# A change to a kernel

A Trainium2 kernel in raw Bass. Each change is traced through the code before it is run; then its result is given, and at the end why.

## The inputs

From the reference program:

~~~python
D_MODEL = 1024
BATCH = 1
SEQ = 256
DEPTH = 2
N_MIXERS = 2
GRID_W = 64
Q_BLOCK = 128
EPS = 1e-6
A_HEAD_DIM = 64
A_N_HEADS = D_MODEL // (2 * A_HEAD_DIM)
A_ROT = A_HEAD_DIM // 4
ROPE_THETA_1D = 500000.0
B_HEAD_DIM = 128
B_N_HEADS = D_MODEL // B_HEAD_DIM
B_N_KV = max(1, B_N_HEADS // 4)
B_GROUP = B_N_HEADS // B_N_KV
ROPE_THETA_AXIAL = 10000.0
D_FF = -(-8 * D_MODEL // (3 * 256)) * 256
N_A_LAYERS = (DEPTH + 1) // 2
N_B_LAYERS = DEPTH // 2
DEPTH_2 = 1
GMLP_WIDTH = 768
GMLP_GROUPS = 4
GMLP_GROUP_DIM = GMLP_WIDTH // GMLP_GROUPS
GMLP_CHUNK = 128
HEAD_DIM = 64
HEADS_PER_GROUP = 4
DILATED_GROUPS = ((128, 1), (512, 4), (2048, 16))
N_ATTN_GROUPS = 3
N_ATTN_HEADS = N_ATTN_GROUPS * HEADS_PER_GROUP
ATTN_WIDTH = N_ATTN_HEADS * HEAD_DIM
ATTN_OUT_WIDTH = HEADS_PER_GROUP * HEAD_DIM
ATTN_BLOCK = 128
ROPE_THETA = 500000.0
ROT_DIM = HEAD_DIM // 4
N_BRANCHES = 2
IN_WIDTH = 2 * GMLP_WIDTH + 3 * ATTN_WIDTH + N_BRANCHES * D_MODEL
D_FF_2 = 2816
def setup_inputs(seed=0):
    out = dict(first_inputs(seed))
    for name, value in second_inputs(seed + 1).items():
        if name != "x":
            out[name + "_2"] = value
    return out
def setup_inputs(seed=0):
    import zlib
    import numpy as np
    out = dict(_drawn_inputs(seed))
    spreads = {}
    factors = {'ada_b': 2.785,
     'norm1_g': 8.0,
     'norm2_g': 5.829,
     'a_lam_q1': 3.585,
     'a_lam_k1': 8.0,
     'a_lam_q2': 8.0,
     'a_subln_g': 8.0,
     'b_qnorm_g': 8.0,
     'b_knorm_g': 8.0,
     'mix_norm_g_2': 4.736,
     'gmlp_norm_g_2': 8.0,
     'ffn_norm_g_2': 10.926,
     'conv_b_2': 31.464,
     'final_norm_g_2': 8.064}
    for name, (base, spread) in spreads.items():
        noise = np.random.default_rng([zlib.crc32(name.encode()), seed]).standard_normal(out[name].shape)
        drawn = base * np.exp(spread * noise) if base else spread * noise
        out[name] = __import__('jax').numpy.asarray(drawn.astype(out[name].dtype))
    for name, factor in factors.items():
        out[name] = (out[name] * factor).astype(out[name].dtype)
    return out
~~~

## The kernel

This version passes the check below. Parts that the changes do not touch are left out, as marked.

~~~python
import math
from contextlib import ExitStack
import numpy as np
import concourse.bass as bass
from concourse import mybir
F32 = mybir.dt.float32
F32R = mybir.dt.float32r
I32 = mybir.dt.int32
ALU = mybir.AluOpType
ACT = mybir.ActivationFunctionType
AX = mybir.AxisListType
P = 128
D = 1024
S = 256
T = S // P
KD = D // P
FF = 2816
KF = FF // P
CH = 512
HC = CH // 2
# ... lines 21 to 28 left out
QKV_A, WO_A, IN_0, OUT_0, QKV_B, WO_B, IN_1, OUT_1 = 0, 24, 32, 76, 98, 110, 118, 162
# ... lines 30 to 34 left out
VECTORS = 12
def fold_table():
    after = dict(zip(range(16, 34), (6, 8, 9, 11, 12, 14, 15, 16, 18, 19, 20, 22, 23, 24, 26, 27, 28, 29)))
# ... lines 38 to 40 left out
    after.update(dict(zip(range(72, 80), (88, 89, 91, 92, 93, 94, 96, 97))))
    after.update(dict(zip(range(80, 88), (98, 99, 104, 105, 114, 115, 116, 117))))
    after.update({88 + n: 130 + 3 * n for n in range(8)})
# ... lines 44 to 51 stand in the diff
CHUNKS_B = (2, 0, 1)
K_STEP_B, K_SCALE_STEP_B = 3, 5
SKEW = 4
# ... lines 55 to 60 left out
HALF = D // 2
# ... lines 62 to 65 left out
def first_steps(steps, n):
    return {step: index for step, index in steps.items() if index < n}
def at(const, turn=None, per=0):
    return const if turn is None else const + turn * per
def cols(start, turn, per, size):
    first = start if turn is None else start + turn * per
    return slice(first, first + size)
def program(nc, x_in, c_in, ada_w, ada_b, norm1_g, norm2_g, a_w_qkv, a_w_o, lq1, lk1, lq2, lk2,
# ... lines 74 to 77 left out
    with ctx:
        def sem(name):
            return ctx.enter_context(nc.semaphore(name))
        def sb(name, shape, dt=F32):
            return ctx.enter_context(nc.sbuf_tensor(name, shape, dt))
        raw = sb("raw", [P, RAW, 2, CH])
        ada = sb("ada", [P, ADA_SLOTS, 2, CH])
        w_hi = sb("w_hi", [P, SPL, 2, CH], F32R)
        w_lo = sb("w_lo", [P, SPL, 2, CH], F32R)
        h_hi = sb("h_hi", [P, KD, S], F32R)
        h_lo = sb("h_lo", [P, KD, S], F32R)
        x = sb("x", [P, T, D])
        ident = sb("ident", [P, P])
        ones = sb("ones", [P, P])
        vecs = sb("vecs", [P, 237])
        cond = sb("cond", [P, KD])
        half = sb("half", [P, 20])
        mod = sb("mod", [P, 8 * VECTORS])
        gains = sb("gains", [P, KD])
        stat = sb("stat", [P, 188])
        ada_acc = sb("ada_acc", [P, 2, CH])
        gate_row = sb("gate_row", [P, D])
# ... lines 100 to 108 left out
        def at_u(name, shape, first, dt=F32):
            return nc.alloc_sbuf_tensor_at(name, shape, dt, offset=u_base + 4 * first)
        def at_p(name, shape, first, dt=F32):
            return nc.alloc_sbuf_tensor_at(name, shape, dt, offset=p_base + 4 * first)
        u_hi = at_u("u_hi", [P, KF, S], 0, F32R)
        u_lo = at_u("u_lo", [P, KF, S], KF * S, F32R)
        qkT = at_u("qkT", [P, 16, S], 0)
        prob_a = at_u("prob_a", [P, 2, 2, T, S], 4096)
        rope_t = at_u("rope_t", [P, T, 32, 16], 4096)
        wgt = at_u("wgt", [P, 2, T, S], 6144)
        wgtT = at_u("wgtT", [P, 2, T, S], 7168)
        att = at_u("att", [P, T, D], 8192)
        swap_b = at_u("swap_b", [P, T, 10, P], 2560)
        prob_b = at_u("prob_b", [P, 2, T, S], 5120)
        probT_b = at_u("probT_b", [P, 2, T, S], 6144)
        rope_b_sb = at_u("rope_b_sb", [P, T, 2, P], 7168)
        gain_b = at_u("gain_b", [P, 2, P], 7680)
        table_b = at_u("table_b", [P, T, 2, 2, P], 7936)
        turned = at_u("turned", [P, T, 8, P], 8960)
        mask_sb = at_u("mask_sb", [P, 1152], 3072)
        prob_c = at_u("prob_c", [P, 2, 1152], 4224)
# ... lines 130 to 135 stand in the diff
        square_d = at_p("square_d", [P, 4, P], 2048)
        square_a = at_p("square_a", [P, T, 10, P], 2560)
        hf = at_p("hf", [P, KD, S], 2048)
        xs = at_p("xs", [P, T, D], 2048)
        res = at_p("res", [P, 2 * T, CH], 4096)
        act_s = at_p("act_s", [P, 2, T, HC], 6144)
        act_u = at_p("act_u", [P, 2, T, HC], 7168)
        av = at_p("av", [P, 2, T, CH], 6144)
# ... lines 144 to 150 stand in the diff
        freq_row = at_p("freq_row", [P, 8], 11392)
        pos_i = at_p("pos_i", [P, T], 11400, I32)
        pos_f = at_p("pos_f", [P, T], 11408)
        ang = at_p("ang", [P, T, 8], 11416)
        ang_n = at_p("ang_n", [P, T, 2, 8], 11432)
        ang_r = at_p("ang_r", [P, T, 2, 8], 11464)
        c_rows = at_p("c_rows", [KD, P], 11504)
        merged = at_p("merged", [P, T, D], 0)
        merged_b = at_p("merged_b", [P, 2 * T, CH], W2_COLS)
        bank = [ctx.enter_context(nc.psum_tensor(f"bank{n}", [P, CH], F32)) for n in range(8)]
# ... lines 161 to 169 left out
        ada_done = sem("ada_done")
        table_ok = sem("table_ok")
        ada_red = sem("ada_red")
        ada_col = sem("ada_col")
# ... lines 174 to 190 left out
        hf_ok = sem("hf_ok")
        h_hi_ok, h_lo_ok = sem("h_hi_ok"), sem("h_lo_ok")
# ... lines 193 to 199 stand in the diff
        u_hi_ok, u_lo_ok = sem("u_hi_ok"), sem("u_lo_ok")
        av_ok, av_t, conv_ok, gelu_ok, cu_ok, c_hi, c_lo = (
# ... lines 202 to 228 left out
        def _(sp):
# ... lines 230 to 236 left out
            def load_wide(m, w, u, c0, turn=None, n=CH, per=2 * CH):
                slot_free(m, turn)
                src = w.rearrange("(k p) n -> p k n", p=P)[:, 2 * u:2 * u + 2, cols(c0, turn, per, n)]
                sp.dma_start(raw[:, m % RAW], src).then_inc(raw_in[m % RAW], 32)
            def load_pair(m, w, u, c0, turn=None):
                slot_free(m, turn)
                v = w.rearrange("(k p) n -> p k n", p=P)
                for half in range(2):
                    src = v[:, 2 * u:2 * u + 2, cols(half * FF + c0, turn, CH, HC)]
# ... lines 246 to 250 left out
            def load_ada(a):
                g, k = divmod(a, 8)
                layer, j = divmod(g, 6)
                if a >= ADA_SLOTS:
                    sp.wait_ge(ada_done, a - ADA_SLOTS + 1)
                src = ada_w[layer][k * P:(k + 1) * P, j * D:(j + 1) * D].rearrange("p (a n) -> p a n", a=2)
# ... lines 257 to 264 left out
            for m in range(8):
                load_wide(m, a_w_qkv[0], m % 4, m // 4 * CH)
            for turn in range(2):
                for j in range(LOOP):
                    load_wide(8 + j, a_w_qkv[0], j % 4, 2 * CH + j // 4 * CH, turn)
            for j in range(8):
                load_tall(WO_A + j, a_w_o[0], j)
            for m in range(2):
                load_pair(IN_0 + m, f_w_in[0], m, 0)
            for m in range(2, 4):
                load_pair(IN_0 + m, f_w_in[0], m, 0)
            for m in range(8):
                load_pair(IN_0 + 4 + m, f_w_in[0], m % 4, (1 + m // 4) * HC)
            for part in range(2):
                for turn in range(2):
                    for j in range(LOOP):
                        load_pair(IN_0 + 12 + 16 * part + j, f_w_in[0], j % 4, (3 + 4 * part + j // 4) * HC, turn)
            for j in range(8):
                load_tall(OUT_0 + j, f_w_out[0], j)
            for k in range(KF):
                if k + 8 < KF:
                    load_tall(OUT_0 + 8 + k, f_w_out[0], 8 + k)
                else:
                    m = k + 8 - KF
                    load_wide(QKV_B + m, b_w_qkv[0], m % 4, CHUNKS_B[m // 4] * CH)
            for m in range(12):
                if m < 4:
                    load_wide(QKV_B + 8 + m, b_w_qkv[0], m, CHUNKS_B[2] * CH)
                else:
                    load_tall(WO_B + m - 4, b_w_o[0], m - 4)
            for m in range(4):
                load_pair(IN_1 + m, f_w_in[1], m, 0)
            for turn in range(5):
                for j in range(LOOP):
                    load_pair(IN_1 + 4 + j, f_w_in[1], j % 4, (1 + j // 4) * HC, turn)
            for k in range(KF):
                load_tall(OUT_1 + k, f_w_out[1], k)
            for turn in range(5):
                for j in range(LOOP):
                    load_wide(IN_C + j, w_in_c[0], j % 4, j // 4 * CH, turn)
            for j in range(4):
                load_wide(IN_C + 40 + j, w_in_c[0], j, 10 * CH)
            for j in range(2):
                slot_free(TAIL_C + j)
                src = w_in_c[0].rearrange("(k p) n -> p k n", p=P)[:, 4 * j:4 * j + 4, 11 * CH:W2_COLS]
# ... lines 310 to 324 left out
            for t in range(T):
                for n in range(2):
                    sp.wait_ge(out_ok, 2 * t + n + 1)
                    sp.dma_start(out[0, t * P:(t + 1) * P, n * HALF:(n + 1) * HALF],
# ... lines 329 to 337 stand in the diff
        def _(pool):
            power = [0]
            nc.gpsimd.memset(ident[:], 0.0).then_inc(const_ok, 1)
            nc.gpsimd.memset(ones[:], 1.0).then_inc(const_ok, 1)
            nc.gpsimd.memset(half[:], -0.5).then_inc(const_ok, 1)
# ... lines 343 to 349 stand in the diff
            def inv_sqrt(first, n, width):
                nc.gpsimd.tensor_scalar(stat[:, RSTD + first:RSTD + first + n], stat[:, SS + first:SS + first + n],
                                        1.0 / width, EPS, ALU.mult, ALU.add).then_inc(pre_tmp, 1)
# ... lines 353 to 357 left out
            def norm(v):
                for t in range(T):
                    pool.wait_ge((sq0, sq1)[t], v + 1)
                    inv_sqrt(t, 1, D).then_inc(rstd_ok, 1)
            def root(r, with_y=False):
                for t in range(T):
# ... lines 364 to 367 left out
                    nc.gpsimd.tensor_scalar(first, mean, after, EPS, ALU.add, ALU.add).then_inc(pre_tmp, 1)
                    power[0] += 1
                    pool.wait_ge(pre_tmp, power[0])
                    if with_y:
                        nc.gpsimd.tensor_scalar(second, first, EPS, mean_y, ALU.mult, ALU.add).then_inc(pre_tmp, 1)
                        power[0] += 1
                        pool.wait_ge(pre_tmp, power[0])
                        nc.gpsimd.tensor_scalar(second, second, after_y, None, ALU.add).then_inc(pre_tmp, 1)
# ... lines 376 to 382 left out
            pool.wait_ge(ada_done, 12)
            side = [pool.dma_start(lam_v[:, n, :], v[0].partition_broadcast(P)) for n, v in enumerate((lq1, lk1, lq2, lk2))]
# ... lines 385 to 388 left out
            for load in side:
                load.then_inc(side_in, 16)
# ... lines 391 to 397 stand in the diff
            pool.dma_start(gain_b[:, 1, :], knorm_g[0].partition_broadcast(P)).then_inc(late_in[0], 16)
            pool.wait_ge(late_in[0], 48)
# ... lines 400 to 410 left out
            for part in range(1, 3):
                if part == 2:
                    pool.wait_ge(qk_sq0, 2)
# ... lines 414 to 419 stand in the diff
            pool.dma_start(mask_sb[:], masks).then_inc(late_in[2], 16)
            pool.dma_start(gmlp_row[:], gmlp_g[0].partition_broadcast(P)).then_inc(late_in[2], 16)
# ... lines 422 to 430 left out
        def _(act):
# ... lines 432 to 512 left out
            def take_chunk(base, done, c, b, turn=None):
                act.wait_ge(mm_done, at(base + 4 * (c + 1), turn, LOOP))
                for t in range(T):
                    last = nc.scalar.activation(proj[:, t, cols(c * CH, turn, 2 * CH, CH)], bank[2 * b + t][:], ACT.Copy)
                last.then_inc(evac, 1)
            def gate_half(n, h):
                act.wait_ge(gate_mm, 2 * n + h + 1)
                nc.scalar.activation(gate_row[:, h * CH:(h + 1) * CH], bank[7][:], ACT.Copy).then_inc(gate_ok, 1)
            def gate(n):
                gate_half(n, 0)
                gate_half(n, 1)
            act.wait_ge(const_ok, 3)
            nc.scalar.activation(stat[:, MISC + 7:MISC + 8], ones[:, 0:1], ACT.Silu)
            act.wait_ge(setup_t, 1)
            nc.scalar.activation(cond[:], bank[5][:, 0:KD], ACT.Silu).then_inc(setup, 1)
            for n, (src, first, rows, group) in enumerate((
# ... lines 529 to 532 left out
            act.dma_start(stage_v[0:96, 2, :], ada_b.rearrange("l (k p) -> (l k) p", p=P)).then_inc(vec_in, 16)
# ... lines 534 to 564 left out
            for i in range(NH + 3):
# ... lines 566 to 574 left out
                if i in (1, 2):
                    gate_half(0, i - 1)
# ... lines 577 to 590 left out
            for m in range(WO_A, IN_0 - SKEW):
                split(m + SPL)
            boundary(0, 0, IN_0, gains, mod[:, 24:32])
            def silu(base, f, c, b, turn=None):
                act.wait_ge(mm_done, at(base + 4 * (c + 1), turn, LOOP))
# ... lines 596 to 602 left out
            def feed_forward(base, f, gate_n):
                for j in range(4):
                    split(base + SPL + j)
                silu(base, f, 0, 0)
                for turn in range(5):
                    for j in range(LOOP):
                        if j % 4 == 3:
                            u_high(f, j // 4, j // 4, turn)
# ... lines 611 to 621 stand in the diff
            def take_chunk_b(n):
                act.wait_ge(mm_done, QKV_B + 4 * n + 4)
                c = CHUNKS_B[n]
                for t in range(T):
                    last = nc.scalar.activation(proj[:, t, c * CH:(c + 1) * CH], bank[n % 2 * 2 + t][:], ACT.Copy)
# ... lines 627 to 658 left out
            for m in range(8):
# ... lines 660 to 663 left out
                if m == 5:
                    gate_half(2, 0)
# ... lines 666 to 669 left out
            gate_half(2, 1)
# ... lines 671 to 701 left out
            boundary(2, 2, IN_1, gains, mod[:, 72:80])
            act.wait_ge(setup_v, 2)
            nc.scalar.activation(ang_r[:], ang_r[:], ACT.Sin).then_inc(setup, 1)
            feed_forward(IN_1, 1, 3)
# ... lines 706 to 724 left out
            def c_exp_of(i):
                act.wait_ge(c_sm, i + 1)
                for t, (first, width) in enumerate(((0, 384), (384, 768))):
# ... lines 728 to 732 left out
            def take_probT(i):
# ... lines 734 to 736 left out
                for q, (first, n) in enumerate(((0, 4), (4, 4), (8, 1))):
# ... lines 738 to 740 left out
            for m in range(16, 46):
# ... lines 742 to 746 left out
                if m - 1 in SCORE_STEPS:
                    c_exp_of(SCORE_STEPS.index(m - 1))
                if m in PROBT_STEPS:
                    take_probT(PROBT_STEPS.index(m))
# ... lines 751 to 760 left out
            for t in range(T):
                last = nc.scalar.activation(proj[:, t, 11 * CH:W2_COLS], bank[t][:, 0:HC], ACT.Copy)
# ... lines 763 to 810 left out
        def _(v_):
# ... lines 812 to 817 left out
            def low(m, turn=None):
# ... lines 819 to 824 left out
                if m in TAKE_AFTER:
                    take_vector(TAKE_AFTER[m])
# ... lines 827 to 829 left out
            def fold(a):
                g, k = divmod(a, 8)
# ... lines 832 to 848 stand in the diff
                v_.wait_ge(x_load, 16 * T)
                ve.tensor_tensor_reduce(out=xn[:, 1], in0=x[:, 1], in1=x[:, 1], scale=1.0, scalar=0.0, op0=ALU.mult,
                                        op1=ALU.add, accum_out=stat[:, SS + 1:SS + 2]).then_inc(sq1, 1)
            def scale_1(n):
# ... lines 853 to 859 stand in the diff
                def affine(kk):
                    v_.wait_ge(t_done, 4 * TURNED[v] + kk + 1)
                    for k in (2 * kk, 2 * kk + 1):
                        last = ve.tensor_scalar(hf[:, k], bank[4 + kk][:, k % 2 * S:(k % 2 + 1) * S], gain[:, k:k + 1],
                                                0.0 if shift is None else shift[:, k:k + 1], ALU.mult, ALU.add)
                    last.then_inc(hf_ok, 1)
                for kk in range(4):
# ... lines 867 to 880 left out
                        last = ve.scalar_tensor_tensor(out=out_, in0=ps, scalar=column, in1=hi, op0=ALU.mult,
                                                       op1=ALU.subtract)
# ... lines 883 to 894 stand in the diff
                else:
                    v_.wait_ge(mm_done, done)
                span = slice(n * HALF, (n + 1) * HALF)
                if gated is not None:
                    v_.wait_ge(gate_ok, 2 * gated + 2)
                    link(ve.tensor_tensor(res[:, 2 * t + n], bank[2 * n + t][:], gate_row[:, span], ALU.mult))
# ... lines 901 to 903 left out
                ve.tensor_tensor(x[:, t, span], more, x[:, t, span], ALU.add).then_inc(part_x, 1)
# ... lines 905 to 907 left out
            def part_scale(r, t):
                v_.wait_ge(root_ok, 2 * r + t + 1)
                if r != 3:
                    ve.tensor_scalar(xn[:, t, HALF:D], x[:, t, HALF:D], stat[:, ROOT + t:ROOT + t + 1], None,
                                     ALU.mult).then_inc(scaled_d, 1)
                else:
                    ve.tensor_scalar(xs[:, t, HALF:D], xn[:, t, HALF:D], stat[:, ROOT_Y + t:ROOT_Y + t + 1], None,
# ... lines 915 to 975 left out
            def minus_lambda():
                v_.wait_ge(side_in, 16 * SIDE)
                for n in range(2):
                    ins = ve.tensor_tensor_reduce(out=lam_v[:, 2 * n], in0=lam_v[:, 2 * n], in1=lam_v[:, 2 * n + 1], scale=1.0,
                                                  scalar=0.0, op0=ALU.mult, op1=ALU.add,
# ... lines 981 to 986 left out
            def angles():
                link(ve.tensor_copy(pos_f[:], pos_i[:]))
                link(ve.tensor_tensor(ang[:], pos_f[:].unsqueeze(2).to_broadcast([P, T, 8]),
                                      freq_row[:].unsqueeze(1).to_broadcast([P, T, 8]), ALU.mult))
# ... lines 991 to 993 left out
                for q, quarter in enumerate((math.pi / 2, 0.0)):
                    n, r = ang_n[:, :, q], ang_r[:, :, q]
                    link(ve.tensor_scalar(n, ang[:], 1 / TWO_PI, quarter / TWO_PI, ALU.mult, ALU.add))
                    link(ve.tensor_scalar(n, n, ROUND, None, ALU.add))
                    link(ve.tensor_scalar(n, n, ROUND, None, ALU.subtract))
                    link(ve.scalar_tensor_tensor(out=r, in0=n, scalar=-hi, in1=ang[:], op0=ALU.mult, op1=ALU.add))
                    link(ve.scalar_tensor_tensor(out=r, in0=n, scalar=-mid, in1=r, op0=ALU.mult, op1=ALU.add))
                    link(ve.scalar_tensor_tensor(out=r, in0=n, scalar=-lo, in1=r, op0=ALU.mult, op1=ALU.add))
                    link(ve.tensor_scalar(r, r, quarter, None, ALU.add))
# ... lines 1003 to 1010 left out
            operand(0, gains[:], mod[:, 0:8], then=lambda kk: low(kk + 1))
# ... lines 1012 to 1016 left out
            def rotate(first, heads, table, tmp, need):
                v_.wait_ge(evac, need)
                q = proj[:, :, first:first + heads * 64].rearrange("p t (h d) -> p t h d", d=64)[:, :, :, 0:16]
                for h in range(2):
                    for t in range(T):
                        last = ve.tensor_tensor(
                            tmp[:, t, :, 8 * h:8 * h + 8], q[:, t, :, 8 - 8 * h:16 - 8 * h],
                            table[:, t, 1, 8 * h:8 * h + 8].unsqueeze(1).to_broadcast([P, heads, 8]), ALU.mult)
                link(last)
                for t in range(T):
                    last = ve.tensor_tensor(q[:, t], q[:, t], table[:, t, 0].unsqueeze(1).to_broadcast([P, heads, 16]), ALU.mult)
                link(last)
                for t in range(T):
                    last = ve.tensor_tensor(q[:, t], q[:, t], tmp[:, t], ALU.add)
# ... lines 1031 to 1041 left out
            def scale_heads(part):
# ... lines 1043 to 1045 left out
                for t in range(T):
                    o = att[:, t, first * P:end * P].rearrange("p (h e) -> p h e", e=P)
                    r = stat[:, RSTD + 2 * first:RSTD + 2 * end].rearrange("p (h t) -> p t h", t=2)[:, t]
                    last = ve.tensor_tensor(o, o, r.unsqueeze(2).to_broadcast([P, end - first, P]), ALU.mult)
                    if part == 2:
                        last.then_inc((xn0, xn1)[t], 1)
            for i in range(NH + 4):
                if i < NH:
# ... lines 1054 to 1057 left out
                                                AX.X, ALU.max)
                    link(last)
                    ve.tensor_scalar(stat[:, NMX + 4 * i:NMX + 4 * i + 4], stat[:, MX + 4 * i:MX + 4 * i + 4], -0.125, None,
# ... lines 1061 to 1068 stand in the diff
                    r = stat[:, RDEN + 4 * h:RDEN + 4 * h + 4]
                    link(ve.reciprocal(r, stat[:, DEN + 4 * h:DEN + 4 * h + 4]))
                    link(ve.scalar_tensor_tensor(out=r[:, 2:4], in0=r[:, 2:4], scalar=neg_lam, in1=stat[:, DEN + 4 * h:DEN + 4 * h + 2],
# ... lines 1072 to 1074 left out
                    for t in range(T):
                        last = ve.scalar_tensor_tensor(out=wgt[:, h % 2, t], in0=prob_a[:, h % 2, 1, t], scalar=r[:, 2 + t:3 + t],
                                                       in1=prob_a[:, h % 2, 0, t], op0=ALU.mult, op1=ALU.add)
# ... lines 1078 to 1091 left out
            for m in range(WO_A, IN_0 - SKEW):
# ... lines 1093 to 1096 left out
            boundary(0, 0, 0, IN_0, gains, mod[:, 24:32], gated=0, before=gains_2)
            def glu(f, c, b, turn=None):
                v_.wait_ge(s_act, at(NCH_FF * f + c + 1, turn, 2))
                for t in range(T):
                    last = ve.tensor_tensor(act_u[:, b, t], bank[2 * b + t][:, HC:CH], act_s[:, b, t], ALU.mult)
                last.then_inc(u_ok, 1)
            def u_low(f, c, b, turn=None):
# ... lines 1104 to 1110 stand in the diff
                for turn in range(5):
                    for j in range(LOOP):
                        if j % 4 == 3:
                            u_low(f, j // 4, j // 4, turn)
                        low(base + 4 + SPL + j, turn)
                        if j % 4 == 3:
                            glu(f, 1 + j // 4, 1 - j // 4, turn)
                for k in range(KF - SKEW):
# ... lines 1119 to 1127 stand in the diff
            def squares_b(h0, h1):
                q = proj[:, 0, h0 * P:h1 * P].rearrange("p (h d) -> p h d", d=P)
                link(ve.tensor_tensor(square_d[:, 0:h1 - h0], q, q, ALU.mult))
                ve.tensor_reduce(stat[:, SS:SS + 20].rearrange("p (h t) -> p t h", t=2)[:, 0, h0:h1], square_d[:, 0:h1 - h0],
                                 AX.X, ALU.add).then_inc(qk_sq0, 1)
            def rotate_b(h0, h1, a):
# ... lines 1134 to 1136 left out
                for e in range(2):
                    for qq in range(2):
                        last = ve.tensor_tensor(sw[:, :, :, qq, e], q[:, :, :, qq, 1 - e],
                                                tab[:, :, qq, e].unsqueeze(2).to_broadcast([P, T, h1 - h0, 32]), ALU.mult)
# ... lines 1141 to 1145 left out
                link(ve.tensor_tensor(to, q, table_b[:, :, a, 0].unsqueeze(2).to_broadcast([P, T, h1 - h0, P]), ALU.mult))
                return ve.tensor_tensor(to, to, swap_b[:, :, h0:h1], ALU.add)
# ... lines 1148 to 1150 left out
            def scale_keys():
# ... lines 1152 to 1154 left out
                for t in range(T):
                    last = ve.tensor_tensor(k[:, t], k[:, t], r[:, t].unsqueeze(2).to_broadcast([P, 2, P]), ALU.mult)
# ... lines 1157 to 1178 left out
                ve.tensor_tensor(h_lo[:, 2 * p:2 * p + 2], bank[7][:].rearrange("p (k s) -> p k s", k=2),
                                 h_hi[:, 2 * p:2 * p + 2].bitcast(F32), ALU.subtract).then_inc(h_lo_ok, 1)
# ... lines 1181 to 1187 stand in the diff
                    v_.wait_ge(evac, 7)
                    squares_b(8, 10)
                    link(rotate_b(8, 10, 1))
# ... lines 1191 to 1198 stand in the diff
            turn(1, 1)
            low(QKV_B + SPL + 8)
# ... lines 1201 to 1234 left out
            def gains_5():
                take_vector(10)
# ... lines 1237 to 1243 stand in the diff
                last = ve.tensor_scalar(x[:, t], xn[:, t], stat[:, ROOT + t:ROOT + t + 1], None, ALU.mult)
            last.then_inc(x_ok, 1)
# ... lines 1246 to 1249 left out
            def spatial():
# ... lines 1251 to 1258 left out
                for t in range(T):
                    for g in range(4):
                        y = y_c[:, t, 192 * g:192 * g + 192]
                        ve.scalar_tensor_tensor(out=y, in0=y, scalar=vecs[:, BSP_V + g:BSP_V + g + 1],
                                                in1=proj[:, t, 192 * g:192 * g + 192], op0=ALU.add, op1=ALU.mult)
            def mask_and_max(i):
# ... lines 1265 to 1267 left out
                for t, (first, width) in enumerate(((0, P), (384, S))):
                    for g in range(3):
                        c0 = first + g * width
                        last = ve.scalar_tensor_tensor(out=prob_c[:, i % 2, c0:c0 + width], in0=bank[2 + g][:, t * S:t * S + width],
                                                       scalar=0.125, in1=mask_sb[:, c0:c0 + width], op0=ALU.mult, op1=ALU.add)
                link(last)
                for t, (first, width) in enumerate(((0, 384), (384, 768))):
# ... lines 1275 to 1290 left out
            for m in range(24, 47):
# ... lines 1292 to 1299 left out
                if m in SCORE_STEPS:
                    mask_and_max(SCORE_STEPS.index(m))
                if m in PV_STEPS:
                    head_out(PV_STEPS.index(m))
# ... lines 1304 to 1310 left out
            for t in range(T):
                for n in range(2):
                    ve.tensor_tensor(merged[:, t, n * CH:(n + 1) * CH], bank[2 * n + t][:],
                                     proj[:, t, 3840 + n * CH:3840 + (n + 1) * CH], ALU.mult)
            def merge(t, n):
# ... lines 1316 to 1320 left out
                link(ve.tensor_tensor(merged_b[:, 2 * t + n], bank[4 + 2 * n + t][:],
                                      proj[:, t, 4864 + n * CH:4864 + (n + 1) * CH], ALU.mult))
                ve.tensor_tensor(merged[:, t, span], merged[:, t, span], merged_b[:, 2 * t + n], ALU.add).then_inc(merge_ok, 1)
# ... lines 1324 to 1336 left out
            def conv(c, b, turn=None):
                v_.wait_ge(av_t, at(c + 1, turn, 2))
                a = bank[4 + b][:].rearrange("p (k s) -> p k s", k=2)
                for tap in (2, 1, 0):
                    d = 2 - tap
                    for k in range(2):
                        w = vecs[:, cols(CONV_V + KF * tap + 2 * c + k, turn, 4, 1)]
                        o = conv_t[:, b, k]
                        if tap == 2:
                            last = ve.tensor_scalar(o, a[:, k], w, vecs[:, cols(CONV_V + KF * 3 + 2 * c + k, turn, 4, 1)],
                                                    ALU.mult, ALU.add)
# ... lines 1348 to 1393 left out
        def _(pe):
            mm = nc.tensor.matmul
            def wide(m, u, b, v, turn=None, wait_operand=False):
# ... lines 1397 to 1401 left out
                for t in range(T):
                    o = bank[2 * b + t][:]
                    for k in range(2):
                        hi, lo = (h[:, 2 * u + k, t * P:(t + 1) * P] for h in (h_hi, h_lo))
                        mm(o, hi, w_hi[:, s, k], start=(u == 0 and k == 0), stop=False)
                        mm(o, hi, w_lo[:, s, k], start=False, stop=False)
                        last = mm(o, lo, w_hi[:, s, k], start=False, stop=(u == 3 and k == 1))
                last.then_inc(mm_done, 1)
            def tall(m, a_hi, a_lo, k, first, last_k, base=0, order=(0, 1), wait_zero=None):
                pe.wait_ge(lo_done, m + 1)
                s = m % SPL
                for n in order:
                    if n == 0 and wait_zero is not None:
                        pe.wait_ge(*wait_zero)
                    for t in range(T):
                        o = bank[base + 2 * n + t][:]
                        hi, lo = (h[:, k, t * P:(t + 1) * P] for h in (a_hi, a_lo))
                        mm(o, hi, w_hi[:, s, n], start=first, stop=False)
                        mm(o, hi, w_lo[:, s, n], start=False, stop=False)
                        last = mm(o, lo, w_hi[:, s, n], start=False, stop=last_k)
                last.then_inc(mm_done, 1)
            def first_wide(m0, o, src):
                for t in range(T):
                    for u in range(4):
# ... lines 1426 to 1431 left out
                        for k in range(2):
                            hi, lo = (h[:, 2 * u + k, t * P:(t + 1) * P] for h in (h_hi, h_lo))
                            mm(bank[t][:], hi, w_hi[:, s, k], start=(u == 0 and k == 0), stop=False)
                            mm(bank[t][:], hi, w_lo[:, s, k], start=False, stop=False)
                            last = mm(bank[t][:], lo, w_hi[:, s, k], start=False, stop=(u == 3 and k == 1))
                        if t == T - 1:
                            last.then_inc(mm_done, 1)
            def part_tall(m0, a_hi, a_lo, k0, count, t, n, base=0, only=False, last_k=True, wait_low=None):
                for j in range(count):
# ... lines 1441 to 1444 left out
                    out_ = bank[base + 2 * n + t][:]
                    hi, lo = (h[:, k0 + j, t * P:(t + 1) * P] for h in (a_hi, a_lo))
                    mm(out_, hi, w_hi[:, s, n], start=(only and j == 0), stop=False)
                    mm(out_, hi, w_lo[:, s, n], start=False, stop=False)
                    last = mm(out_, lo, w_hi[:, s, n], start=False, stop=(last_k and j == count - 1))
# ... lines 1450 to 1452 left out
            def last_tall(m0, a_hi, a_lo, k0, count=SKEW, base=0, only=False, between=None):
                for t in range(T):
                    for n in range(2):
                        last = part_tall(m0, a_hi, a_lo, k0, count, t, n, base, only)
# ... lines 1457 to 1460 left out
            def half_transposes(o, t, src):
                for h in range(2):
# ... lines 1463 to 1468 left out
                    for k in range(4 * h, 4 * h + 4):
# ... lines 1470 to 1473 left out
                        last = nc.tensor.transpose(to, src[:, t, k * P:(k + 1) * P], ident[:])
                        if k + 1 in [k1 for k0, k1 in pieces(o)]:
                            last.then_inc(half_t, 1)
            def transposes(v, src):
                for t in range(T):
                    pe.wait_ge((xn0, xn1)[t], TURNED[v] + 1)
                    for kk in range(4):
                        if t == 0 and kk == 3 and v == 7:
                            pe.wait_ge(xn1, TURNED[v] + 1)
                        for k in range(2):
                            last = nc.tensor.transpose(bank[4 + kk][:, k * S + t * P:k * S + (t + 1) * P],
                                                       src[:, t, (2 * kk + k) * P:(2 * kk + k + 1) * P], ident[:])
                        if t == T - 1:
                            last.then_inc(t_done, 1)
# ... lines 1488 to 1494 stand in the diff
            def reduce_after(m):
# ... lines 1496 to 1505 stand in the diff
            pe.wait_ge(vec_in, 16 * VECS)
            nc.tensor.transpose(bank[7][:, 0:53], stage_v[0:53, 0, :], ident[0:53, 0:53])
            nc.tensor.transpose(bank[7][:, CONV_V:CONV_V + 88], stage_v[0:88, 1, :], ident[0:88, 0:88])
            nc.tensor.transpose(bank[7][:, ADAB_V:ADAB_V + 96], stage_v[0:96, 2, :], ident[0:96, 0:96]).then_inc(setup_t, 1)
            pe.wait_ge(setup_p, 1)
            for g in range(4):
                last = nc.tensor.transpose(bank[6][:, g * P:(g + 1) * P], w_sp[:, g], ident[:])
# ... lines 1513 to 1517 left out
            pe.wait_ge(ada_col, 2)
# ... lines 1519 to 1521 left out
            def qk_transposes(n, f):
                if n >= 4:
                    pe.wait_ge((qk_d, qk_a)[n % 2], n // 2 - 1)
                for k in range(2):
                    for t in range(T):
                        last = nc.tensor.transpose(bank[4 + n % 4][:, k * S + t * P:k * S + (t + 1) * P],
                                                   proj[:, t, (2 * f + k) * P:(2 * f + k + 1) * P], ident[:])
# ... lines 1529 to 1542 left out
            for i in range(NH + 3):
                if i < NH:
# ... lines 1545 to 1550 left out
                    for c in range(2):
                        for t in range(T):
                            last = mm(bank[2 * (i % 2) + c][:, t * S:(t + 1) * S], qkT[64 * c:64 * c + 64, i, t * P:(t + 1) * P],
                                      qkT[64 * c:64 * c + 64, 8 + i, :], start=True, stop=True)
                    last.then_inc(sc_ok, 1)
                if i in (1, 2):
                    gate(0, i - 1)
                if 2 <= i < NH + 2:
# ... lines 1559 to 1562 left out
                    for t in range(T):
                        for k in range(2):
                            last = nc.tensor.transpose(bank[4 + h % 2][:, k * S + t * P:k * S + (t + 1) * P],
                                                       wgt[:, h % 2, t, k * P:(k + 1) * P], ident[:])
                    last.then_inc(wgt_t, 1)
                if i >= 3:
# ... lines 1569 to 1575 stand in the diff
                    for t in range(T):
                        for k in range(2):
                            last = mm(bank[6 + h % 2][:, t * P:(t + 1) * P], wgtT[:, h % 2, k, t * P:(t + 1) * P],
# ... lines 1579 to 1587 left out
            def u_transpose(f, c, b, turn=None):
                pe.wait_ge(u_ok, at(NCH_FF * f + c + 1, turn, 2))
                for k in range(2):
                    for t in range(T):
                        last = nc.tensor.transpose(bank[4 + b][:, k * S + t * P:k * S + (t + 1) * P],
                                                   act_u[:, b, t, k * P:(k + 1) * P], ident[:])
                last.then_inc(u_t, 1)
            def feed_forward(base, f, v, gate_n):
                first_wide(base, v, xn)
                for turn in range(5):
                    for j in range(LOOP):
                        if j % 4 == 3:
# ... lines 1600 to 1605 stand in the diff
                        u_transpose(f, NCH_FF - 1, 0)
                    if k % 2 == 0:
                        pe.wait_ge(u_lo_ok, NCH_FF * f + k // 2 + 1)
# ... lines 1609 to 1615 stand in the diff
            feed_forward(IN_0, 0, 0, 1)
            half_transposes(1, 0, xn)
            def pair_transposes_b(src, b):
                for k in range(2):
                    for t in range(T):
                        last = nc.tensor.transpose(bank[b][:, k * S + t * P:k * S + (t + 1) * P],
                                                   src[:, t, k * P:(k + 1) * P], ident[:])
# ... lines 1623 to 1631 left out
            def scores_b(i):
# ... lines 1633 to 1636 left out
                for t in range(T):
                    last = mm(bank[4 + i % 3][:, t * S:(t + 1) * S], qkT[:, i, t * P:(t + 1) * P], qkT[:, 8 + i // 4, :],
                              start=True, stop=True)
                last.then_inc(sc_ok, 1)
            def prob_transposes_b(h):
                pe.wait_ge(wgt_ok, 8 + h + 1)
                for t in range(T):
                    for k in range(2):
                        last = nc.tensor.transpose(bank[4 + h % 3][:, k * S + t * P:k * S + (t + 1) * P],
                                                   prob_b[:, h % 2, t, k * P:(k + 1) * P], ident[:])
                last.then_inc(wgt_t, 1)
            def times_v_b(p):
                if p == 0:
                    pe.wait_ge(gate_ok, 6)
                else:
                    pe.wait_ge(h_lo_ok, 4 * OLD[4] + p)
                for h in (2 * p, 2 * p + 1):
                    pe.wait_ge(wgt_ev, 8 + h + 1)
                    v0 = 1280 + h // 4 * P
                    for k in range(2):
                        last = mm(bank[7][:, h % 2 * S:h % 2 * S + S], proj[:, k, v0:v0 + P], probT_b[:, h % 2, k],
# ... lines 1658 to 1665 left out
            for m in range(4, 8):
                wide(QKV_B + m, m % 4, 1, 3)
                reduce_after(QKV_B + m)
                if m == 4:
                    gate(2, 0)
# ... lines 1671 to 1674 left out
            gate(2, 1)
# ... lines 1676 to 1714 left out
            feed_forward(IN_1, 1, 2, 3)
# ... lines 1716 to 1814 left out
            def av_transpose(c, b, turn=None):
                pe.wait_ge(av_ok, at(c + 1, turn, 2))
                for half_, bk in enumerate((4 + b, 6 + b)):
                    for k in range(2):
                        for t in range(T):
                            c0 = half_ * HC + k * P
# ... lines 1821 to 1872 left out
~~~

## The check

Each version is built for the chip and then run in the instruction-level simulator with its race detector on. The run must end, and the outputs must be finite and agree with the reference within bounds. A version can fail by a data race, a semaphore race, a deadlock, NaN or inf, wrong values, a read of memory that it has not written, or a refusal by the build. The simulator fills memory that was never written with NaN and refuses most reads of bytes that still belong to an earlier tile.

## Change 1, to the kernel above

~~~diff
--- before.py
+++ after.py
@@ -44,8 +44,11 @@
     return after
 FOLD_AFTER = fold_table()
 LOAD_BEFORE = {**FOLD_AFTER, 34: 30, 35: 31, 36: 32, 37: 32, 38: 33}
-REDUCE_AFTER = {12: 2, 23: 3, 46: 5, 59: 6, 72: 7, 85: 8, 93: 9, 147: 11}
-TAKE_AFTER = {19: 2, 55: 5, 68: 6, 81: 7, 94: 8, 99: 9, 156: 11}
+REDUCE_AFTER = {23: 3, 59: 6, 72: 7, 93: 9}
+TAKE_AFTER = {68: 6, 81: 7, 99: 9}
+GATES = (2, 5, 8, 11)
+COLUMN = {g: n for n, g in enumerate(g for g in range(VECTORS) if g not in GATES)}
+SHARED_WITH = {4: 0, 6: 4, 7: 6, 9: 7, 10: 3}
 QK_STEPS_A = (19, 20, 21, 22)
 QK_ORDER_A = (0, 4, 1, 5, 2, 6, 3, 7)
 HEADS_A = ((0, 4), (4, 7), (7, 8))
@@ -130,6 +133,7 @@
         probT_c = at_u("probT_c", [P, 9, P], 6528)
         y_c = at_u("y_c", [P, T, D], 7680)
         gmlp_row = at_u("gmlp_row", [P, 768], 9728)
+        ada_u = at_u("ada_u", [P, D], 10240)
         rope_tc = at_u("rope_tc", [P, T, 24, 16], 10496)
         proj = at_p("proj", [P, T, W2_COLS], 0)
         xn = at_p("xn", [P, T, D], 0)
@@ -144,7 +148,7 @@
         conv_t = at_p("conv_t", [P, 2, 2, S], 8192)
         row = at_p("row", [P, D], 9216)
         ada_late = at_p("ada_late", [P, D], 8192)
-        diag = at_p("diag", [P, 4, P], 10240)
+        ada_row = at_p("ada_row", [P, D], 9216)
         stage_v = at_p("stage_v", [P, 3, P], 10752)
         lam_v = at_p("lam_v", [P, 4, 64], 11136)
         w_sp = at_p("w_sp", [P, 4, P], 9216)
@@ -193,7 +197,8 @@
         res_ok = sem("res_ok")
         x_ok = sem("x_ok")
         evac = sem("evac")
-        gate_diag, gate_mm, gate_ok = sem("gate_diag"), sem("gate_mm"), sem("gate_ok")
+        gate_mm, gate_ok = sem("gate_mm"), sem("gate_ok")
+        bias_zero, bias_in = sem("bias_zero"), sem("bias_in")
         s_act = sem("s_act")
         u_ok = sem("u_ok")
         u_t = sem("u_t")
@@ -329,9 +334,11 @@
                                  x[:, t, n * HALF:(n + 1) * HALF]).then_inc(stored, 16)
             sp.wait_ge(stored, 32 * T)
         def acc_of(g):
-            if g == 10:
-                return ada_late[:]
-            return gate_row[:] if g in (1, 3) else ada_acc[:].rearrange("p a n -> p (a n)")
+            if g in (1, 8):
+                return gate_row[:] if g == 1 else ada_late[:]
+            if g in (2, 5):
+                return ada_u[:]
+            return ada_row[:] if g in (3, 10) else ada_acc[:].rearrange("p a n -> p (a n)")
         def sums_of(g):
             return bank[0 if g < 2 else 6][:, 0:8]
         @block.gpsimd
@@ -343,7 +350,14 @@
             pool.wait_ge(const_ok, 3)
             nc.gpsimd.affine_select(out=ident[:], in_=ident[:], compare_op=ALU.not_equal, fill=1.0, base=0,
                                     pattern=[[-1, P]], channel_multiplier=1).then_inc(const_ok, 1)
+            def bias_row(g):
+                layer, j = divmod(g, 6)
+                n = GATES.index(g)
+                nc.gpsimd.memset(acc_of(g), 0.0).then_inc(bias_zero, 1)
+                pool.wait_ge(bias_zero, n + 1)
+                pool.dma_start(acc_of(g)[0:1], ada_b[layer:layer + 1, j * D:(j + 1) * D]).then_inc(bias_in, 16)
             pool.dma_start(w_sp[:], w_spatial[0].rearrange("g t s -> t g s")).then_inc(side_in, 16)
+            bias_row(2)
             pool.wait_ge(side_in, 16)
             nc.gpsimd.affine_select(out=w_sp[:], in_=w_sp[:], compare_op=ALU.is_ge, fill=0.0, base=0,
                                     pattern=[[0, 4], [-1, P]], channel_multiplier=1).then_inc(setup_p, 1)
@@ -391,7 +405,10 @@
             for first, end in HEADS_A:
                 pool.wait_ge(o_sq, end)
                 inv_sqrt(2 * first, 2 * (end - first), P).then_inc(qk_r, 1)
+            pool.wait_ge(gate_mm, 2)
+            bias_row(5)
             root(0)
+            bias_row(8)
             pool.wait_ge(mm_done, OUT_0 + 14)
             pool.dma_start(rope_b_sb[:], rope_b.rearrange("(t p) a d -> p t a d", p=P)).then_inc(late_in[0], 16)
             pool.dma_start(gain_b[:, 0, :], qnorm_g[0].partition_broadcast(P)).then_inc(late_in[0], 16)
@@ -414,6 +431,8 @@
                 pool.wait_ge(qk_sq1, part + 1)
                 inv_sqrt(8 * (part - 1), 8, P).then_inc(qk_r, 1)
             root(2)
+            pool.wait_ge(ada_red, COLUMN[9] + 1)
+            bias_row(11)
             pool.wait_ge(mm_done, IN_1 + 4)
             pool.dma_start(row[:], final_g.partition_broadcast(P)).then_inc(late_in[1], 16)
             pool.wait_ge(mm_done, IN_C)
@@ -611,11 +630,13 @@
                         split(base + 4 + SPL + j, turn)
                         if j % 4 == 3:
                             silu(base, f, 1 + j // 4, 1 - j // 4, turn)
+                        if f == 0 and 8 * turn + j in (18, 22):
+                            gate_half(gate_n, (8 * turn + j - 18) // 4)
                 for k in range(KF - SKEW):
                     if k == 3:
                         u_high(f, NCH_FF - 1, 0)
                     split(base + 4 * NCH_FF + SPL + k)
-                    if k in (15, 17):
+                    if f == 1 and k in (15, 17):
                         gate_half(gate_n, (k - 15) // 2)
             feed_forward(IN_0, 0, 1)
             boundary(1, 1, QKV_B, gains, mod[:, 48:56])
@@ -832,17 +853,22 @@
                 acc, w = acc_of(g), ada[:, a % ADA_SLOTS].rearrange("p a n -> p (a n)")
                 v_.wait_ge(ada_in[a % ADA_SLOTS], 16 * (a // ADA_SLOTS + 1))
                 if k == 0:
-                    if g >= 2 and g != 10:
-                        v_.wait_ge(ada_red, 2 if g == 3 else 3 if g == 4 else g)
+                    if g in SHARED_WITH:
+                        v_.wait_ge(ada_red, COLUMN[SHARED_WITH[g]] + 1)
                     if g:
                         v_.wait_ge(ada_done, a)
-                    ve.tensor_scalar(acc, w, cond[:, 0:1], None, ALU.mult).then_inc(ada_done, 1)
+                    if g in GATES:
+                        v_.wait_ge(bias_in, 16 * (GATES.index(g) + 1))
+                        ve.scalar_tensor_tensor(out=acc, in0=w, scalar=cond[:, 0:1], in1=acc, op0=ALU.mult,
+                                                op1=ALU.add).then_inc(ada_done, 1)
+                    else:
+                        ve.tensor_scalar(acc, w, cond[:, 0:1], None, ALU.mult).then_inc(ada_done, 1)
                 else:
                     v_.wait_ge(ada_done, a)
                     ve.scalar_tensor_tensor(out=acc, in0=w, scalar=cond[:, k:k + 1], in1=acc, op0=ALU.mult,
                                             op1=ALU.add).then_inc(ada_done, 1)
             def take_vector(g):
-                v_.wait_ge(ada_red, g + 1)
+                v_.wait_ge(ada_red, COLUMN[g] + 1)
                 ve.tensor_tensor(mod[:, 8 * g:8 * g + 8], sums_of(g), vecs[:, ADAB_V + 8 * g:ADAB_V + 8 * g + 8],
                                  ALU.add).then_inc(ada_col, 1)
             def square_1(n):
@@ -853,7 +879,7 @@
                 v_.wait_ge(rstd_ok, 2 * n + 2)
                 ve.tensor_scalar(xn[:, 1], x[:, 1], stat[:, RSTD + 1:RSTD + 2], None, ALU.mult).then_inc(xn1, 1)
             def make_gains(first, g):
-                v_.wait_ge(ada_col, g + 1)
+                v_.wait_ge(ada_col, COLUMN[g] + 1)
                 ve.scalar_tensor_tensor(out=gains[:], in0=mod[:, 8 * g:8 * g + 8], scalar=1.0,
                                         in1=vecs[:, first:first + KD], op0=ALU.add, op1=ALU.mult).then_inc(gain_ok, 1)
             def operand(v, gain=None, shift=None, column=None, then=None):
@@ -883,12 +909,6 @@
                     last.then_inc(h_lo_ok, 1)
                     if then is not None:
                         then(kk)
-            def gate(n, first, h):
-                if 2 * n + h:
-                    v_.wait_ge(gate_mm, 2 * n + h)
-                c0 = first + 4 * h
-                ve.tensor_tensor(diag[:], ident[:].unsqueeze(1).to_broadcast([P, 4, P]),
-                                 mod[:, c0:c0 + 4].unsqueeze(2).to_broadcast([P, 4, P]), ALU.mult).then_inc(gate_diag, 1)
             def part_residual(r, s, done, t, n, gated=None):
                 if 2 * t + n < 3:
                     v_.wait_ge(part_mm, 3 * s + 2 * t + n + 1)
@@ -1061,8 +1081,6 @@
                                      ALU.mult).then_inc(nmx_ok, 1)
                 if i == 0:
                     take_vector(3)
-                if i < 2:
-                    gate(0, 16, i)
                 if 1 <= i <= NH:
                     h = i - 1
                     v_.wait_ge(exp_ok, h + 1)
@@ -1104,7 +1122,7 @@
                 v_.wait_ge(u_hi_ok, at(NCH_FF * f + c + 1, turn, 2))
                 ve.tensor_tensor(u_lo[:, cols(2 * c, turn, 4, 2), :], bank[4 + b][:].rearrange("p (k s) -> p k s", k=2),
                                  u_hi[:, cols(2 * c, turn, 4, 2), :].bitcast(F32), ALU.subtract).then_inc(u_lo_ok, 1)
-            def feed_forward(base, f, gate_n, gate_c):
+            def feed_forward(base, f):
                 for j in range(4):
                     low(base + SPL + j)
                 glu(f, 0, 0)
@@ -1119,9 +1137,7 @@
                     if k == 3:
                         u_low(f, NCH_FF - 1, 0)
                     low(base + 4 * NCH_FF + SPL + k)
-                    if k in (12, 15):
-                        gate(gate_n, gate_c, (k - 12) // 3)
-            feed_forward(IN_0, 0, 1, 40)
+            feed_forward(IN_0, 0)
             def gains_3():
                 make_gains(N1_V + KD, 7)
             boundary(1, 1, 1, QKV_B, gains, mod[:, 48:56], gated=1, before=gains_3)
@@ -1181,7 +1197,6 @@
             def take_queries(p):
                 v_.wait_ge(qk_t, 8 + 1 + p + 1)
                 ve.tensor_copy(qkT[:, 2 * p:2 * p + 2], bank[4 + 2 * p % 3][:].rearrange("p (k s) -> p k s", k=2)).then_inc(qk_d, 1)
-            gate(2, 64, 0)
             for m in range(8):
                 if m == K_STEP_B:
                     v_.wait_ge(table_ok, 1)
@@ -1191,8 +1206,6 @@
                 if m == K_SCALE_STEP_B:
                     scale_keys()
                 low(QKV_B + SPL + m)
-                if m == 6:
-                    gate(2, 64, 1)
             v_.wait_ge(qk_t, 8 + 1)
             ve.tensor_copy(qkT[:, 8:10], bank[4][:].rearrange("p (k s) -> p k s", k=2)).then_inc(qk_d, 1)
             turn(0, 1)
@@ -1237,7 +1250,7 @@
                 make_gains(N2_V + KD, 10)
             boundary(2, 2, 2, IN_1, gains, mod[:, 72:80], gated=2, before=gains_5)
             angles()
-            feed_forward(IN_1, 1, 3, 88)
+            feed_forward(IN_1, 1)
             boundary(3, 3, 3, IN_C, vecs[:, MIX_V:MIX_V + KD], gated=3)
             v_.wait_ge(root_x, 2)
             for t in range(T):
@@ -1488,7 +1501,7 @@
             def reduce_vector(g):
                 pe.wait_ge(ada_done, 8 * (g + 1))
                 if g:
-                    pe.wait_ge(ada_col, g)
+                    pe.wait_ge(ada_col, COLUMN[g])
                 for q in range(8):
                     last = mm(sums_of(g)[:, q:q + 1], acc_of(g)[:, q * P:(q + 1) * P], ones[:, 0:1], start=True, stop=True)
                 last.then_inc(ada_red, 1)
@@ -1496,10 +1509,12 @@
                 if m in REDUCE_AFTER:
                     reduce_vector(REDUCE_AFTER[m])
             def gate(n, h):
-                pe.wait_ge(gate_diag, 2 * n + h + 1)
+                g = GATES[n]
+                if h == 0:
+                    pe.wait_ge(ada_done, 8 * (g + 1))
                 if 2 * n + h:
                     pe.wait_ge(gate_ok, 2 * n + h)
-                mm(bank[7][:], ones[:], diag[:].rearrange("p k s -> p (k s)"), start=True, stop=True).then_inc(gate_mm, 1)
+                mm(bank[7][:], ones[:], acc_of(g)[:, h * CH:(h + 1) * CH], start=True, stop=True).then_inc(gate_mm, 1)
             pe.wait_ge(const_ok, 4)
             pe.wait_ge(c_load, 16)
             nc.tensor.transpose(bank[5][:, 0:KD], c_rows[:], ident[0:KD, 0:KD]).then_inc(setup_t, 1)
@@ -1569,7 +1584,7 @@
                     h = i - 3
                     pe.wait_ge(wgt_ev, h + 1)
                     if h == 0:
-                        pe.wait_ge(ada_col, 4)
+                        pe.wait_ge(ada_col, COLUMN[3] + 1)
                         pe.wait_ge(gate_ok, 2)
                     if h >= 2:
                         pe.wait_ge(o_ok, h - 1)
@@ -1600,6 +1615,8 @@
                             u_transpose(f, j // 4, j // 4, turn)
                         wide(base + 4 + j, j % 4, 1 - j // 4, v, turn)
                         reduce_after(base + 4 + 8 * turn + j)
+                        if f == 0 and 8 * turn + j in (16, 20):
+                            gate(gate_n, (8 * turn + j - 16) // 4)
                 down = base + 4 * NCH_FF
                 for k in range(KF - SKEW):
                     if k == 3:
@@ -1609,7 +1626,7 @@
                     tall(down + k, u_hi, u_lo, k, k == 0, False, order=(1, 0),
                          wait_zero=(u_ok, NCH_FF * (f + 1)) if k == 0 else None)
                     reduce_after(down + k)
-                    if k in (14, 17):
+                    if f == 1 and k in (14, 17):
                         gate(gate_n, (k - 14) // 3)
                 pe.wait_ge(u_lo_ok, NCH_FF * (f + 1))
                 last_tall(down + KF - SKEW, u_hi, u_lo, KF - SKEW)
~~~

### Trace

1. Hunks in order.
- Tables: `REDUCE_AFTER` and `TAKE_AFTER` lose the gate vectors 2, 5, 8 and 11. `COLUMN` gives 0:0, 1:1, 3:2, 4:3, 6:4, 7:5, 9:6, 10:7. `SHARED_WITH` is new.
- Buffers: `ada_u` is added at u word 10240. `diag` goes and `ada_row` is added at p word 9216.
- Semaphores: `gate_diag` goes; `bias_zero` and `bias_in` come.
- `acc_of`: 1 uses gate_row, 8 ada_late, 2 and 5 ada_u, 3 and 10 ada_row, the rest (0, 4, 6, 7, 9, 11) ada_acc.
- Pool: `bias_row` at four places.
- ACT: `gate_half` for f=0 moves to loop steps 18 and 22.
- Vector: `fold` adds onto the bias row; counts go through `COLUMN`; vector `gate` and its calls go.
- PE: `gate` reads the accumulator with `ones`; for f=0 it sits at loop steps 16 and 20 on bank 7.

2. Is the arithmetic the same? The accumulator starts at zero, with `ada_b` in partition 0. Eight folds add `w * cond`. `mm(bank[7][:], ones[:], acc_of(g)[:, h * CH:(h + 1) * CH]` sums partitions into all 128 output rows, 512 fp32 columns, one bank. Bias is counted once. Operand kinds are legal, and GpSimd touches only SBUF.

3. Do the column counts agree? The takes are 0, 1, 3, 4, 6, 7, 9, 10. Reduce 3 waits `ada_col` 2, take 3 waits `ada_red` 3, and the h == 0 wait becomes 3. Reduce 9 waits 6 and reduce 10 waits 7. `pe.wait_ge(ada_col, 2)` still means vectors 0 and 1. Counts in left-out lines cannot be checked.

4. Accumulator reuse.
- ada_acc order is 0, 4, 6, 7, 9, 11: waits on `ada_red` of 1, 4, 5, 6, and 7 in Pool before `bias_row(11)`.
- ada_row goes from 3 to 10, with `ada_red` 3.
- ada_u goes from 2 to 5, after `pool.wait_ge(gate_mm, 2)`, which both gate-0 matmuls must reach.

5. Does ada_u collide in the u region? It occupies words 10240 to 11264. `att` ends at 8192+2048 = 10240, so layer A leaves it free. `u_lo` starts at 5632, and its k=18 is at 5632+4608 = 10240, so chunks 9 and 10 overwrite ada_u. Gate 1 reads it after PE loop steps 16 and 20. Chunk 9 is written at turn 4, j=7, after `u_hi_ok` that follows a later PE transpose. PE matmuls complete in program order, so that read is covered. `turned` and `rope_tc` come later.

6. Does ada_late collide? It occupies p words 8192 to 9216. Layer A's proj t=1 starts at 5888 and ends at 8960, so its V columns lie there. `bias_row(8)` follows `root(0)`, after the output projection that consumes attention. Layer B's proj t=1 ends at 5888+1536 = 7424. Gate 2 is read in QKV_B; proj C comes later.

7. Does ada_row collide? It occupies 9216 to 10240, shared with `w_sp` and `row`. Fold 24 follows low step 18, well after the setup transposes of `w_sp`. `row` loads after `mm_done` 122; the reduction of 10 feeds `gains_5`, before IN_1=118. The exact reduce line is left out, but it feeds an earlier value.

8. Can gate 1 deadlock? PE reaches step 52 (36+16) and waits `ada_done` 48. The old table reduced vector 5 after step 46, so fold 47 is scheduled by then. Fold 40 waits `bias_in` 32; Pool issues that DMA before `root(0)`, waiting only on `o_sq` and `gate_mm` 2 from attention. PE step 20 waits `gate_ok` 3, given by ACT at step 18, which waits the matmul of step 16. The cycle does not form.

9. With `diag` gone, is gate_row overwritten too soon? ACT writes it for gate 1 after PE's loop step 16. That step consumes the operand built from boundary 0, whose residual already read gate_row. Gate 2 likewise follows boundary 1. Bank 7's earlier operand readers precede those wide matmuls; the waits inside `first_wide` are left out.

10. Does `bias_in` identify the DMA that it counts? Four DMAs share it, each adding 16, and Vector waits 16, 32, 48, 64. First: `bias_row(2)` is waited at fold 16, and `bias_row(5)` issues only after gate 0, hence after that wait. Fourth: `bias_row(11)` waits for reduce 9, which follows fold 64's wait for 48. These two pairs are ordered.

11. The middle pair: Pool runs `bias_row(5)`, `root(0)`, `bias_row(8)`. Pool never waits on `bias_in`. Before `bias_row(8)`, only Vector's fold 40 could prove DMA 5 landed. Does fold 40 precede `root(0)`? Fold 33 is at step 29, and 34 to 38 have loads placed at 30 to 33. The entries for 39 to 71 are left out. The old reduction at step 46 needs fold 47 by about low step 50, and with 72 at 88 the spacing is roughly 8 folds per 13 steps, which puts fold 40 near 38. The boundary's `part_scale` waits `root_ok` before the feed-forward lows are reached. So fold 40 appears to lie after `root(0)`, and `bias_row(8)` can issue with no order against it.

12. Consequence: with DMA 5 and DMA 8 both outstanding, the count is 16 plus parts of two transfers. `v_.wait_ge(bias_in, 16 * (GATES.index(g) + 1))` for 32 can be met by increments of either. The Trainium skill's DMA page says exactly this of two in-flight DMAs sharing one semaphore, and that one queue does not order their completion. Being issued by one engine does not close it. Real time probably separates them, since the output projection runs between, but no printed semaphore does. Other partial waits in the kernel avoid this: `side_in` is waited at 16 before its later loads, `late_in` waits totals, and `raw_in` is per slot. Because of the same weak wait, fold 40's read of row 0 of ada_u is also unordered with DMA 5.

13. Weighing: buffers, counts, and gate order close on the printed lines. The one open place is `bias_in` between vectors 5 and 8, with the fold position inferred from spacing. The forecast is a semaphore race at fold 40's wait, with the dependent data race second. A pass remains possible if the hidden table puts fold 40 earlier or the detector counts one queue's DMAs as ordered.

Verdict before the run: it fails with a semaphore race (chance of passing: 36 in 100).

### Result

The version failed with a semaphore race.

~~~text
SemaphoreRace: DVE (I-3372) waits for semaphore $146 bias_in >= 32, which can be met by Pool (I-1098) (incremented it to 32) and also by Pool (I-1109) (incremented it to 48): on hardware the wait may pass after either.
~~~

## Trying a fix

Steps 11 and 12 found it: I-1098 is the DMA of `bias_row(5)`, I-1109 that of `bias_row(8)`, and I-3372 is fold 40's wait for 32. Pool must wait for the earlier bias DMA; placed in `bias_row`, that guards every pair.

~~~diff
--- before.py
+++ after.py
@@ -354,4 +354,6 @@
                 layer, j = divmod(g, 6)
                 n = GATES.index(g)
+                if n:
+                    pool.wait_ge(bias_in, 16 * n)
                 nc.gpsimd.memset(acc_of(g), 0.0).then_inc(bias_zero, 1)
                 pool.wait_ge(bias_zero, n + 1)
~~~

Each later bias DMA is now issued only after all 16 increments of the one before it, so its increments come after those that fold 40's wait counts. The new waits need only DMAs that Pool has already issued, so they can close no cycle. No count or space changes. The remaining risk is a second fault behind this one, such as the reuse of `ada_late` or `ada_row`, or a count in a left-out line. Chance of passing: 82 in 100.

The patched version passed the check.

The run confirms the cure: fold 40's wait for 32 now implies that vector 5's row has landed (the patched version was not run on a chip). Only the call for vector 8 needed the wait; the pairs of step 10 were ordered already, so their two new waits are redundant. Placed before the `memset`, the wait also holds back that write to `ada_late`, which does not need it. The run shows no second fault.

## Why change 1 failed

The rule is in the Trainium skill's DMA page: with two DMAs in flight on one semaphore, a wait for the first one's total can pass before the first has landed, because each engine posts its own +1. A chip could so let the fold read row 0 of `ada_u` without all of its bias. Before the change no bias DMA fed a fold: `take_vector` added the bias from `vecs`.

The trace in hindsight. The forecast was right, by the true cause. Steps 11 and 12 decided it, and both hold.

Step 11 placed fold 40 after `root(0)` from spacing, because the table entries for folds 39 to 71 are left out; the result settles that nothing orders that wait against the third DMA. Step 6, on what `root(0)` follows, step 9, on the waits inside `first_wide`, and step 7, on the reduction of vector 10, also rest partly on left-out lines. The patched version bears out their findings in the simulator only. The dependent data race of step 12, fold 40's read of `ada_u`, is closed by the same Pool wait.

To carry over. When several DMAs add to one semaphore and a wait counts only some of them, check that the issuing engine, or a chain of waits, proves the full count of those before any later one is issued. A wait for the total of all of them needs no such order. Issue from one queue does not prove it.
